# A change to a kernel

A Trainium2 kernel in raw Bass. Each change is traced through the code before it is run; then its result is given, and at the end why.

## The inputs

From the reference program:

~~~python
D_MODEL = 2048
BATCH = 1
SEQ = 256
DEPTH = 2
HEAD_DIM = 128
ATTN_WIDTH = D_MODEL // 2
N_Q_HEADS = ATTN_WIDTH // HEAD_DIM
N_KV_HEADS = max(1, N_Q_HEADS // 4)
GQA_GROUP = N_Q_HEADS // N_KV_HEADS
KV_WIDTH = N_KV_HEADS * HEAD_DIM
WINDOW = 128
BLOCK = 128
GMLP_WIDTH = D_MODEL - ATTN_WIDTH
GMLP_HEAD_DIM = 128
N_GMLP_HEADS = GMLP_WIDTH // GMLP_HEAD_DIM
CHUNK = 128
IN_WIDTH = ATTN_WIDTH + 2 * KV_WIDTH + 2 * GMLP_WIDTH
D_FF = 5632
CONV_WIDTH = 3
ROPE_THETA = 10000.0
EPS = 1e-6
MASK_VALUE = -1e30
DEPTH_2 = 1
ATTN_HEAD_DIM = 64
D_ATTN = D_MODEL // 2
N_ATTN_HEADS = D_ATTN // ATTN_HEAD_DIM
ROT_DIM = ATTN_HEAD_DIM // 4
ROPE_THETA_2 = 500000.0
DILATED_PATTERNS = ((128, 1), (512, 4), (2048, 16))
ATTN_BLOCK = 128
SSM_HEAD_DIM = 64
D_SSM = D_MODEL // 2
N_SSM_HEADS = D_SSM // SSM_HEAD_DIM
SSM_GROUPS = 4
SSM_STATE = 128
CONV_WIDTH_2 = 4
SSD_CHUNK = 128
D_CONV = D_SSM + 2 * SSM_GROUPS * SSM_STATE
DT_MIN = 1e-3
DT_MAX = 1e-1
D_MIX = D_ATTN + D_SSM
def setup_inputs(seed=0):
    out = dict(first_inputs(seed))
    for name, value in second_inputs(seed + 1).items():
        if name != "x":
            out[name + "_2"] = value
    return out
def setup_inputs(seed=0):
    import zlib
    import numpy as np
    out = dict(_drawn_inputs(seed))
    spreads = {}
    factors = {'q_norm_g': 7.435,
     'k_norm_g': 7.569,
     'sink': 8.0,
     'sgu_ln_g': 8.0,
     'sgu_ln_b': 8.0,
     'b_s': 6.525,
     'attn_out_g': 4.281,
     'sgu_out_g': 4.956,
     'norm2_g': 4.859,
     'conv_b': 8.0,
     'g_mix_2': 3.328,
     'g_q_2': 8.0,
     'g_k_2': 8.0,
     'g_attn_out_2': 6.392,
     'conv_b_2': 4.388,
     'd_skip_2': 18.049,
     'g_ssm_out_2': 6.296,
     'g_cross_2': 8.0,
     'g_mem_2': 8.0,
     'g_cq_2': 8.0,
     'g_ck_2': 8.0,
     'g_mlp_2': 12.584}
    for name, (base, spread) in spreads.items():
        noise = np.random.default_rng([zlib.crc32(name.encode()), seed]).standard_normal(out[name].shape)
        drawn = base * np.exp(spread * noise) if base else spread * noise
        out[name] = jnp.asarray(drawn.astype(out[name].dtype))
    for name, factor in factors.items():
        out[name] = (out[name] * factor).astype(out[name].dtype)
    return out
~~~

## The kernel

This version passes the check below. Parts that the changes do not touch are left out, as marked.

~~~python
import math
from contextlib import ExitStack, contextmanager
import numpy as np
import concourse.bass as bass
from concourse import mybir
F32 = mybir.dt.float32
F32R = mybir.dt.float32r
I32 = mybir.dt.int32
ALU = mybir.AluOpType
ACT = mybir.ActivationFunctionType
AX_X = mybir.AxisListType.X
P = 128
T = 256
TB = T // P
D = 2048
KC = D // P
LAYERS = 2
# ... lines 18 to 26 left out
BLOCKS1 = FF1 // 512
# ... lines 28 to 37 left out
P_IN, P_OUT, P_FF = 0, IN1, IN1 + KC
# ... lines 39 to 48 left out
E_MIX, E_QG, E_KG, E_AG, E_SG, E_CROSS, E_MEM, E_CQG, E_CKG, E_MLP = 0, 16, 17, 18, 26, 34, 50, 66, 67, 68
# ... lines 50 to 65 left out
LAYER_SUMS = 8 + 4 * BLOCKS1
# ... lines 67 to 72 left out
def build(nc, x, xT, weights, wdt, params1, params2, consts, consts1, conv_rows, ln_rows, gain_rows, mix_rows, w_s, b_s, mem, positions, out):
    ctx = ExitStack()
    with ctx:
        sem = lambda name: ctx.enter_context(nc.semaphore(name))
        place = {"at": nc.sbuf_base + (-nc.sbuf_base) % 32}
        def at(name, shape, dt, offset):
            return nc.alloc_sbuf_tensor_at(name, [P, *shape], dt, offset=offset)
# ... lines 80 to 86 left out
        xs = fixed("x_stream", [TB, D])
        AA = place["at"]
        acts = fixed("acts", [2, KC, T], F32R)
        act_hi, act_lo = acts[:, 0], acts[:, 1]
        acts_in = acts[:].rearrange("p a c t -> p c a t")
        HA = place["at"]
        h_hi = fixed("h_hi", [2, 4, T], F32R)
        h_lo = fixed("h_lo", [2, 4, T], F32R)
        AR = place["at"]
        assert place["at"] == AR
# ... lines 97 to 115 left out
        KB = 1024
        proj = arena
        actsb = at("actsb", [KC, 2, T], F32R, AR)
        actb_hi, actb_lo = actsb[:, :, 0], actsb[:, :, 1]
        cst1 = at("consts1_sb", [NJ], F32, AR + 32 * KB)
        wst = at("w_s_sb", [8, P], F32, AR + 37 * KB)
        prm1 = at("params1_sb", [LAYERS * NP1 + KC], F32, AR + 41 * KB)
        assert 4 * (LAYERS * NP1 + KC) <= KB
        gr = at("gate_tokens", [TB, 512], F32, AA)
        ur = at("up_tokens", [TB, 512], F32, AA + 4 * KB)
        prev = [at(n, [TB, 512], F32, AA + (8 + 4 * i) * KB) for i, n in enumerate(("gate_prev", "up_prev"))]
        next_ = [at(n, [TB, 512], F32, AA + (16 + 4 * i) * KB) for i, n in enumerate(("gate_next", "up_next"))]
# ... lines 128 to 133 stand in the diff
        x_fm = at("x_features", [KC, T], F32, HA)
        sq_x = at("sq_x", [KC, T], F32, AR + 16 * KB)
        wdt_sb = at("wdt_sb", [KC * SSM_HEADS], F32, HA + 4 * KB)
        wdt_hi = at("wdt_hi", [KC * SSM_HEADS + 112], F32R, HA + 5 * KB)
        wdt_lo = at("wdt_lo", [KC * SSM_HEADS + 112], F32R, HA + 6 * KB + 512)
# ... lines 139 to 141 left out
        SK = place["at"]
        fixed("side", [10, T])
        rows = [at(n, [4, 512], F32, o) for n, o in (("gate_rows", AA + 24 * KB), ("up_rows", SK))]
        pt1 = at("pt1", [TB, 4, T], F32, SK)
        kvt = at("key_value_tokens", [TB, 512], F32, AR + 42 * KB)
        qt = [at(f"query_tokens{g}", [TB, 512], F32, AR + (G1 + 4 * g) * KB) for g in range(2)]
        qr = [at(f"roped_queries{g}", [TB, 512], F32, AR + (U1 + 4 * g) * KB) for g in range(2)]
        head_sq = at("head_squares", [20, P], F32, HA)
        tables = [at("query_tables", [2, TB, P], F32, AR + 46 * KB)]
        gain_sb = at("gain_rows_sb", [4, P], F32, AR + V1 * KB)
        gv = at("gate_values", [TB, 1024], F32, AR + G1 * KB)
# ... lines 153 to 158 stand in the diff
        swapped_k = at("swapped_keys", [TB, KV_HEADS, P], F32, SK + 6 * KB)
        tables.append(at("key_tables", [2, TB, P], F32, SK + 8 * KB))
        qf2 = fixed("query_factors", [4, HEADS2 * TB])
        qf = qf2[:, :, 0:HEADS * TB]
        kf = qf2[:, :, HEADS * TB:HEADS * TB + KV_HEADS * TB]
        mix_hi = at("mix_hi", [8, T], F32R, HA)
        mix_lo = at("mix_lo", [8, T], F32R, HA + 8 * KB)
        s_ha = at("scores_h", [2, 4, 2 * T], F32, HA)
# ... lines 167 to 172 left out
        dta = at("dt_a_columns", [TB, 3, 32], F32, HA + 12 * KB)
        qk_tok = [at(f"qk_tokens{g}", [TB, 512], F32, AR + (XBC2 + 4 * g) * KB) for g in range(4)]
        qk_sq = [at(f"qk_squares{g}", [TB, 512], F32, SK + 4 * g * KB) for g in range(2)]
        rot_a = at("rotated_a", [TB, 8, 16], F32, SK + 8 * KB)
        rot_b = at("rotated_b", [TB, 8, 16], F32, SK + 9 * KB)
# ... lines 178 to 181 left out
        sq_y = at("sq_y", [8, T], F32, AR + K2 * KB)
        pt2 = at("pt2", [TB, 4, T], F32, SK)
        xdt = at("xdt", [TB, 8 * P], F32, SK)
        cv = at("conv_tmp", [2, T], F32, SK + 8 * KB)
        vt2 = at("vt2", [TB, 8 * P], F32, AR + V2 * KB)
        dec = at("decay", [2, 4, 3 * P], F32, AR + K2 * KB)
        cbm = at("cbm", [SSM_GROUPS, 3 * P], F32, AR + (XBC2 + 8) * KB)
        dtr = at("dt_rows", [4, T], F32, HA)
        mem_sb = at("mem_sb", [KC, T], F32, AR + 32 * KB)
        k_tok, q_tok = (at(n, [TB, 512], F32, AR + (32 + 4 * i) * KB) for i, n in enumerate(("key_tokens_x", "query_tokens_x")))
        k_fm, q_fm = (at(n, [4, T], F32, AR + (40 + 4 * i) * KB) for i, n in enumerate(("keys_x", "queries_x")))
        vt3 = at("vt3", [TB, 4 * P], F32, SK)
        kq_sq = at("cross_squares", [TB, 512], F32, SK + 4 * KB)
# ... lines 195 to 222 left out
        act_hi_done = sem("act_hi_done")
        act_ready = sem("act_ready")
        squares_ready = sem("squares_ready")
        x_squared = sem("x_squared")
        x_tokens_in, wdt_in, wdt_hi_done, wdt_ready = (sem(n) for n in ("x_tokens_in", "wdt_in", "wdt_hi_done", "wdt_ready"))
# ... lines 228 to 231 left out
        added = sem("added")
# ... lines 233 to 253 left out
        conv_base = sem("conv_base")
        conv_done = sem("conv_done")
        silu_done = sem("silu_done")
        h_ready = sem("h_ready")
# ... lines 258 to 263 stand in the diff
        gate_ready, gated = sem("gate_ready"), sem("gated")
        scores_ready, negmax_ready, exps_ready, shares_ready, probs_ready = (
            sem(n) for n in ("scores_ready", "negmax_ready", "exps_ready", "shares_ready", "probs_ready"))
        probsT_ready, probsT_copied, heads_ready, heads_copied = (
# ... lines 268 to 284 left out
        class Chain:
# ... lines 286 to 292 left out
            def loop(self, count, per):
                base, n = self.base, self.n
                with self.eng.Fori(0, count) as i:
                    self.base, self.n = base + n + i * per, 0
# ... lines 297 to 302 stand in the diff
            x_parts = xT.rearrange("(c p) t -> p c t", p=P)
            half = PIECE // 2
            sp.dma_start(w_raw[:, 0, 0:half], weights[0, :, 0:half]).then_inc(half_in, 16)
            sp.dma_start(x_fm[:, 0:4], x_parts[:, 0:4]).then_inc(x_in[0], 16)
# ... lines 307 to 319 left out
            for j in range(DOWN):
                sp.wait_ge(added, S_END - DOWN + j + 1)
                cols = slice(512 * j, 512 * j + 512)
                sp.dma_start(y[:, :, cols], xs[:, :, cols]).then_inc(out_done, 16)
            sp.wait_ge(out_done, 16 * DOWN)
        @block.gpsimd
        def _(pool):
# ... lines 327 to 347 left out
            pool.dma_start(xs[:], x.rearrange("(b p) d -> p b d", p=P)).then_inc(x_tokens_in, 16)
            for l in range(LAYERS):
# ... lines 350 to 353 left out
                pool.wait_ge(added, l * LAYER_SUMS + 1)
# ... lines 355 to 392 left out
            pool.wait_ge(added, S_OUT2 - 4)
            pool.dma_start(wdt_sb[:], wdt.rearrange("p c h -> p (c h)")).then_inc(wdt_in, 16)
            for n in range(4):
                pool.wait_ge(heads_copied, LAYERS * 2 + n + 1)
                add_squares(SQ0, SU0, n, proj[:, Q2 + 2 * n:Q2 + 2 * n + 2], N0 - 1)
            pool.wait_ge(act_ready, KC + LAYERS * PREPS + KC)
# ... lines 399 to 407 left out
        def _(pe):
            mm = nc.tensor.matmul
            A_IN, B_IN = (act_hi, act_lo), (actb_hi, actb_lo)
# ... lines 411 to 454 left out
            def by_pass(p, bank, chunks, ready):
                for term in range(3):
                    for c in chunks:
                        if term == 0:
                            if c == chunks[0]:
                                pe.wait_ge(*ready[0])
                            pe.wait_ge(act_hi_done, 4 * p + c + 1)
                        elif term == 1 and c == chunks[0]:
                            pe.wait_ge(*ready[1])
                        elif term == 2:
                            pe.wait_ge(act_ready, 4 * p + c + 1)
# ... lines 466 to 484 left out
            def x_quarter(j, sums, ready):
                pe.wait_ge(added, sums)
                pe.wait_ge(act_ready, ready)
                turned(4 + 2 * (j % 2), xs, j).then_inc(x_turned, 1)
# ... lines 489 to 506 left out
            def mixed(p, group, acts, ready=None):
                for q in range(2):
                    if ready is not None:
                        pe.wait_ge(act_ready, ready + 4 * q + 4)
# ... lines 511 to 533 left out
            for l in range(LAYERS):
                P0, N0, S0, A0, SU0 = l * LAYER_PIECES, l * NORMS + 1, l, l * PREPS, l * SUMMED + 1
                D0 = l * LAYER_SUMS + 1
# ... lines 537 to 604 left out
                for m in range(IN1):
# ... lines 606 to 609 left out
                    elif g == 0:
                        if l and q == 0:
                            pe.wait_ge(added, D0 - 1)
                        pe.wait_ge(act_ready, A0 + 4 * q + 4)
                    elif q == 0 and g == 1 and l:
                        pe.wait_ge(added, D0)
# ... lines 616 to 628 left out
                for j in range(4):
                    if j < 2:
                        pe.wait_ge(gate_copied, 4 * l + 3 + j)
                    else:
                        pe.wait_ge(added, D0 + j - 1)
# ... lines 634 to 638 left out
                for j in range(4):
                    pe.wait_ge(added, D0 + 3 + j)
                    p = O0 + 8 + 2 * j
                    if j == 0:
                        pe.wait_ge(act_ready, A0 + KC + 12)
                    tokens(p, p % W_SLOTS, A_IN, 0, 2 * (j % 2), True, False)
                    if j == 0:
                        pe.wait_ge(act_ready, A0 + KC + 16)
# ... lines 647 to 651 left out
                U0, H0, D1 = 2 * l * BLOCKS1, l * BLOCKS1, D0 + 8
                def half_turned(half):
                    pe.wait_ge(up_copied, U0 + 2 * BLOCKS1 - 1 + half)
                    turned(4 + 2 * half, (gr, ur)[half], 0).then_inc(halves_turned, 1)
                def step(b, par, first=False, last=False):
                    p = F0 + UP1 + (b - 1) * (UP1 + DOWN)
                    for half in range(2):
                        if first:
                            pe.wait_ge(up_copied, U0 + half + 1)
                        pe.wait_ge(added, D1 + 4 * (b - 2) + 3 + half)
# ... lines 662 to 666 left out
                    for j in range(DOWN):
                        if j < 2:
                            pe.wait_ge(up_copied, U0 + 2 * b + j + 1)
                        pe.wait_ge(added, D1 + 4 * (b - 1) + j - 1)
# ... lines 671 to 673 left out
                for half in range(2):
                    pe.wait_ge(added, D1 - 1 + half)
                    for q in range(4):
                        if half == 0:
                            pe.wait_ge(act_ready, A0 + 2 * KC + 4 * q + 4)
                        tokens(F0 + 4 * half + q, q, B_IN, 4 * q, 2 * half, q == 0, q == 3)
                        if q == 0 and half == 0:
                            x_quarter(3, D1, A0 + 2 * KC + 8)
                step(1, 1, True)
                with pe.Fori(0, (BLOCKS1 - 3) // 2) as i:
                    step(2 * i + 2, 0)
                    step(2 * i + 3, 1)
                step(BLOCKS1 - 1, 0, last=True)
                pe.wait_ge(h_split, H0 + BLOCKS1)
                D2 = D1 + 4 * (BLOCKS1 - 1)
# ... lines 689 to 696 stand in the diff
                for c in range(KC):
                    hi, lo = (w[:, c * SSM_HEADS:c * SSM_HEADS + P] for w in (wdt_hi, wdt_lo))
                    mm(ps[:, 6, 0:T], hi, act_hi[:, c], start=c == 0, stop=False)
                    mm(ps[:, 6, 0:T], hi, act_lo[:, c], start=False, stop=False)
                    last = mm(ps[:, 6, 0:T], lo, act_hi[:, c], start=False, stop=c == KC - 1)
# ... lines 702 to 721 left out
            def qk_turned2(g):
                pe.wait_ge(heads_roped, LAYERS * 3 + g + 1)
# ... lines 724 to 731 left out
            def head_scores2(n):
                pe.wait_ge(qk_features, LAYERS * 3 + 2 * (n // 2) + 2)
# ... lines 734 to 754 left out
            def probs_transposed2(n):
                pe.wait_ge(negmax_ready, B0 + 2 * (n // 2) + 2)
                if n == 0:
                    pe.wait_ge(qk_features, LAYERS * 3 + 4)
# ... lines 759 to 864 left out
            for m in range(IN2):
# ... lines 866 to 875 left out
                else:
                    if g == 0:
                        if q == 0:
                            pe.wait_ge(added, S_OUT2 - 1)
                        pe.wait_ge(act_ready, A0 + 4 * q + 4)
                    elif q == 0:
                        if g == 1:
                            pe.wait_ge(added, S_OUT2)
# ... lines 884 to 889 left out
            for j in range(4):
                if j < 2:
                    pe.wait_ge(acc_free, W_END + 2 + 2 * j)
                else:
                    pe.wait_ge(added, S_OUT2 + j - 1)
# ... lines 895 to 901 left out
            for j in range(4):
                pe.wait_ge(added, S_OUT2 + 3 + j)
                mixed(P_OUT2 + 8 + 2 * j, j, A_IN, A0 + KC + 8 if j == 0 else None)
            pe.wait_ge(added, S_CO - 1)
            for q in range(4):
                pe.wait_ge(act_ready, A0 + 2 * KC + 4 * q + 4)
# ... lines 908 to 916 left out
            for q in range(4):
                pe.wait_ge(act_ready, A0 + 3 * KC + 4 * q + 4)
                if q == 3:
                    pe.wait_ge(heads_roped, LAYERS * 3 + 5)
# ... lines 921 to 925 left out
            def cross_scores():
                pe.wait_ge(qk_features, LAYERS * 3 + 6)
# ... lines 928 to 952 left out
            for j in range(4):
                if j >= 2:
                    pe.wait_ge(added, S_CO + j - 1)
# ... lines 956 to 976 left out
            def step2(b, par, first=False):
# ... lines 978 to 987 left out
                for j in range(DOWN):
                    pe.wait_ge(added, S_FF2 + 4 * (b - 1) + j - 1)
                    tokens(p + UP2 + j, j, (h_hi[:, 1 - par], h_lo[:, 1 - par]), 0, 2 * (j % 2))
            pe.wait_ge(added, S_FF2 - 1)
            for q in range(4):
                pe.wait_ge(act_ready, A0 + 4 * KC + 4 * q + 4)
# ... lines 994 to 1001 left out
            for j in range(4):
                pe.wait_ge(added, S_END - 6 + j + 1)
                tokens(PIECES - DOWN + j, j, (h_hi[:, 1], h_lo[:, 1]), 0, 2 * (j % 2))
        @block.scalar
        def _(act):
            A = nc.scalar.activation
            step = Chain(act, act_step)
            def split(p, s):
                act.wait_ge(raw_in[s], 4 * (p - s) + 16)
                A(w_hi[:, s], w_raw[:, s], ACT.Identity).then_inc(hi_done, 1)
            def rounded(dst, src, gain):
                return A(dst, src, ACT.Identity, scale=gain)
# ... lines 1014 to 1016 left out
            def prep(dst, src, cols, gains):
                for c in cols:
                    rounded(dst[:, c], src[:, c], gains(c)).then_inc(act_hi_done, 1)
# ... lines 1020 to 1029 left out
            def softmax_scaled(n, s, buf, causal=False):
                act.wait_ge(shares_ready, n + 1)
                for i in range(4):
                    for b in range(TB):
                        tile = s[:, i, keys_of(b, causal)]
                        last = A(tile, tile, ACT.Identity, scale=buf[:, 5, 2 * i + b:2 * i + b + 1])
                last.then_inc(probs_ready, 1)
            def copy_probs(n, bank, dst):
                act.wait_ge(probsT_ready, n + 1)
                A(dst[:], psb(bank, 8), ACT.Identity).then_inc(probsT_copied, 1)
            def copy_heads(n, bank, dst, chunks):
                act.wait_ge(heads_ready, n + 1)
                A(dst, psb(bank, chunks), ACT.Identity).then_inc(heads_copied, 1)
            def x_squared(n, j, sums):
                act.wait_ge(added, sums)
                for b in range(TB):
                    k = 8 * n + 2 * j + b
                    if k:
                        act.wait_ge(x_squares, k)
                    A(x_sq, xs[:, b, 512 * j:512 * j + 512], ACT.Square, accum_out=sst[:, b, j:j + 1]).then_inc(x_squares, 1)
            def x_hi(n, j, dst, gains):
                act.wait_ge(x_turned, n + j + 1)
# ... lines 1052 to 1057 stand in the diff
            half = PIECE // 2
            act.dma_start(prm1[:, 0:KC], params1[:, 0:KC]).then_inc(gains_in, 16)
            act.wait_ge(half_in, 16)
            A(w_hi[:, 0, 0:half], w_raw[:, 0, 0:half], ACT.Identity).then_inc(half_hi, 1)
            act.wait_ge(gains_in, 16)
            first_gain = lambda c: prm1[:, C_N1 + c:C_N1 + c + 1]
            for j in range(4):
                act.wait_ge(x_in[j], 16)
                prep(act_hi, x_fm, range(4 * j, 4 * j + 4), first_gain)
                if j == 0:
                    act.wait_ge(raw_in[0], 16)
                    A(w_hi[:, 0, half:], w_raw[:, 0, half:], ACT.Identity).then_inc(hi_done, 1)
                elif j == 1:
                    act.wait_ge(second_half_in, 16)
                    A(w_hi[:, 1, 0:half], w_raw[:, 1, 0:half], ACT.Identity).then_inc(half_hi, 1)
                    act.wait_ge(raw_in[1], 16)
                    A(w_hi[:, 1, half:], w_raw[:, 1, half:], ACT.Identity).then_inc(hi_done, 1)
                else:
                    split(j, j)
            for j in range(4):
                A(sq_x[:, 4 * j:4 * j + 4], x_fm[:, 4 * j:4 * j + 4], ACT.Square).then_inc(first_squares, 1)
            def tick(p, s):
# ... lines 1080 to 1086 stand in the diff
                    act.wait_ge(acc_done, P0 + 4 * g + 4)
                    act.wait_ge(x_factors, 2 * l + 1)
                    for b in range(TB):
                        A((kvt, *qt)[g][:, b], ps[:, 2 * g + b, :], ACT.Identity, scale=r_x[:, b:b + 1])
# ... lines 1091 to 1103 left out
                def features_copied(g):
                    act.wait_ge(qk_turned, 3 * l + g + 1)
                    dst, bank, n = ((K1, 6, 2), (Q1, 6, 4), (Q1 + 4, 4, 4))[g]
                    A(proj[:, dst:dst + n], psb(bank, n), ACT.Identity).then_inc(qk_features, 1)
# ... lines 1108 to 1129 left out
                def sgu_hi():
                    act.wait_ge(acc_done, P0 + IN1)
                    act.wait_ge(sgu_turned, l + 1)
                    for c in range(8):
                        src = ps[:, 4 + c // 2, c % 2 * T:(c % 2 + 1) * T]
                        rounded(act_hi[:, c], src, g1(C_SG + c)).then_inc(act_hi_done, 1)
# ... lines 1136 to 1138 left out
                def attention_hi(cs):
                    act.wait_ge(heads_copied, l * 2 + 2)
                    for c in cs:
                        rounded(mix_hi[:, c], proj[:, Q1 + c], g1(C_AG + c)).then_inc(act_hi_done, 1)
# ... lines 1143 to 1215 left out
                F0, U0, H0, T0, D1 = P0 + P_FF, 2 * l * BLOCKS1, l * BLOCKS1, l * (BLOCKS1 - 1), D0 + 8
# ... lines 1217 to 1238 left out
                def hidden_moved(b, quads):
                    if quads[0] == 0:
                        act.wait_ge(up_turned, T0 + b + 1)
                    blocks = gs[:].rearrange("p a t -> p (a t)").rearrange("p (b c f) -> p c b f", b=TB, c=4)
                    places = hf[:].rearrange("p c (b t) -> p c b t", b=TB)
# ... lines 1244 to 1249 left out
                def hidden_hi(b, par):
                    act.wait_ge(h_moved, T0 + b + 1)
                    A(h_hi[:, par], hf[:], ACT.Identity).then_inc(h_hi_done, 1)
                def last_hidden_hi():
                    act.wait_ge(h_ready, H0 + BLOCKS1)
                    A(h_hi[:, 0], hm[:], ACT.Identity).then_inc(h_hi_done, 1)
# ... lines 1256 to 1283 left out
                x_squared(2 * l, 3, D1)
                tick(F0 + 1, 1)
                x_hi(X0, 3, actb_hi, ffn_gain)
# ... lines 1287 to 1295 left out
                with act.Fori(0, (BLOCKS1 - 3) // 2) as i:
                    step1(2 * i + 2, 0)
                    step1(2 * i + 3, 1)
                step1(BLOCKS1 - 1, 0, last=True)
# ... lines 1300 to 1312 stand in the diff
            def softplus_parts():
                act.wait_ge(softplus_in, 1)
                step(A(dtr[0:16, 1], dtr[0:16, 1], ACT.Exp))
                step(A(prm2[0:16, NP2:NP2 + 1], prm2[0:16, E_ALOG:E_ALOG + 1], ACT.Exp))
                A(dtr[0:16, 1], dtr[0:16, 1], ACT.Ln, bias=1.0).then_inc(softplus_out, 1)
            def group_copied(g):
                act.wait_ge(acc_done, P_IN2 + 4 * g + 4)
                act.wait_ge(x_factors, 2 * LAYERS + 1)
                for b in range(TB):
# ... lines 1322 to 1325 left out
                    last = A(dst, src, ACT.Identity, scale=r_x[:, b:b + 1])
# ... lines 1327 to 1329 left out
            def qk_root(g):
                act.wait_ge(head_ms, LAYERS * 3 + g + 1)
                f = (kf2, qf2)[g % 2]
                A(by_block(f[:, 1], g), by_block(f[:, 0], g), ACT.Sqrt).then_inc(head_root, 1)
            def features_copied2(g):
                act.wait_ge(qk_turned, LAYERS * 3 + g + 1)
                dst = (K2, Q2)[g % 2] + 4 * (g // 2)
                A(proj[:, dst:dst + 4], psb(6 - 2 * (g % 2), 4), ACT.Identity,
                  scale=e((E_KG, E_QG)[g % 2])).then_inc(qk_features, 1)
            def conv_last_tap(c):
# ... lines 1340 to 1342 left out
                A(cv[:, c % 2], proj[:, XBC2 + c], ACT.Identity, scale=e(E_CONV + 5 * c + 3),
# ... lines 1344 to 1353 left out
            def attention_hi2(cs):
                act.wait_ge(heads_copied, B0 + 4)
                act.wait_ge(probsT_ready, B0 + 4)
                for c in cs:
                    rounded(mix_hi[:, c], proj[:, Q2 + c], e(E_AG + c)).then_inc(act_hi_done, 1)
            exps2 = lambda n: softmax_exps(B0 + n, s_ha[:, (n + 1) % 2], soft[:, n % 2], causal=True)
            scaled2 = lambda n: softmax_scaled(B0 + n, s_ha[:, (n + 1) % 2], soft[:, n % 2], True)
            def probs2(n):
                act.wait_ge(probsT_ready, B0 + n + 1)
                A(pt2[:, 0], psb(4, 4), ACT.Identity)
                A(pt2[:, 1, :, P:T], psb(6, 4)[:, :, P:T], ACT.Identity).then_inc(probsT_copied, 1)
# ... lines 1365 to 1435 left out
            A(wdt_hi[:, 256:], wdt_sb[:, 0:112], ACT.Identity).then_inc(wdt_hi_done, 1)
# ... lines 1437 to 1457 left out
            for c in range(8):
                if c % 2 == 0:
                    act.wait_ge(mixed_ready, c // 2 + 1)
                rounded(act_hi[:, c], y2[:, c], e(E_SG + c)).then_inc(act_hi_done, 1)
            def memory_input(m):
                rounded(actb_hi[:, m], mem_sb[:, m], e(E_MEM + m)).then_inc(act_hi_done, 1)
# ... lines 1464 to 1471 left out
            cross_gain = lambda c: e(E_CROSS + c)
            def cross_copied(k):
                act.wait_ge(acc_done, (P_KV, P_CQ)[k] + 4)
                act.wait_ge(*((mem_factor, 1), (x_factors, 2 * LAYERS + 2))[k])
                r = (r_m, r_x)[k]
                for b in range(TB):
                    last = A((k_tok, q_tok)[k][:, b], ps[:, 2 * k + b, :], ACT.Identity, scale=r[:, b:b + 1])
                last.then_inc(mix_copied, 1)
            def cross_squared(k):
                act.wait_ge(mix_copied, 7 + k)
                act.wait_ge(head_ms, LAYERS * 3 + 4 + k)
                A(kq_sq[:], (k_tok, q_tok)[k][:], ACT.Square).then_inc(squares_ready, 1)
            def cross_root(k):
                act.wait_ge(head_ms, LAYERS * 3 + 5 + k)
                f = (kf2, qf2)[k]
                A(f[:, 1, 0:8], f[:, 0, 0:8], ACT.Sqrt).then_inc(head_root, 1)
            def cross_features(k):
                act.wait_ge(qk_turned, LAYERS * 3 + 5 + k)
                if k == 0:
                    act.wait_ge(gains_ready, 1)
                    A(k_fm[:], psb(6, 4), ACT.Identity, scale=e(NP2)).then_inc(qk_features, 1)
                else:
                    A(q_fm[:], psb(4, 4), ACT.Identity).then_inc(qk_features, 1)
            def value_copied(kb):
                A(vt3[:, kb], ps[:, kb, :], ACT.Identity, scale=r_m[:, kb:kb + 1]).then_inc(vt_copied, 1)
            tick(P_KV, 0)
            x_squared(4, 3, S_CO)
# ... lines 1499 to 1510 stand in the diff
            tick(P_CQ + 1, 1)
            cross_root(0)
            tick(P_CQ + 2, 2)
# ... lines 1514 to 1530 left out
            for i, hs in enumerate((slice(0, 2), slice(2, 3), slice(3, 4))):
                act.wait_ge(heads_ready, B0 + 5 + i)
                A(act_hi[:, hs], ps[:, 4:8, 0:T][:, hs], ACT.Identity).then_inc(co_hi_done, 1)
            H0 = LAYERS * BLOCKS1
            mlp_gain = lambda c: e(E_MLP + c)
            tick(P_CO, 0)
            tick(P_CO + 1, 1)
# ... lines 1538 to 1547 stand in the diff
                for t in range(TB):
                    last = A(gr[:, t], ps[:, t, :], ACT.Relu)
                last.then_inc(up_copied, 1)
            def first_squared():
# ... lines 1552 to 1554 left out
            def low_copied(b, p):
                act.wait_ge(acc_done, p)
                act.wait_ge(relu_squared, b)
                A(uf[:], ps[:, 4:8, T:2 * T], ACT.Identity).then_inc(up_copied, 1)
            def hidden2(b, par):
                act.wait_ge(relu_squared, b + 1)
                A(h_hi[:, par], hm[:], ACT.Identity).then_inc(h_hi_done, 1)
# ... lines 1562 to 1582 left out
        def _(dve):
            V = nc.vector
            tt, stt, ts = V.tensor_tensor, V.scalar_tensor_tensor, V.tensor_scalar
            step = Chain(dve, dve_step)
            hi_of = lambda ap: ap.bitcast(F32)
            def split(p, s):
                dve.wait_ge(hi_done, p + 1)
                tt(w_lo[:, s], w_raw[:, s], hi_of(w_hi[:, s]), ALU.subtract).then_inc(w_ready, 1)
            def inverse_root(k, o, y, dim, rows=slice(0, P), bufs=(ms, root, tmp)):
# ... lines 1592 to 1595 left out
                step(V.reciprocal(y[rows], root[rows]))
                step(stt(tmp[rows], y[rows], -0.5, y[rows], ALU.mult, ALU.mult))
                step(tt(tmp[rows], tmp[rows], ms[rows], ALU.mult))
                return stt(y[rows], tmp[rows], 1.5, y[rows], ALU.add, ALU.mult)
            def prep(k0, dst, src, cols, gains):
                for i, c in enumerate(cols):
                    dve.wait_ge(act_hi_done, k0 + i + 1)
                    stt(dst[1][:, c], src(c), gains(c), hi_of(dst[0][:, c]), ALU.mult, ALU.subtract).then_inc(act_ready, 1)
            A_IN, B_IN = (act_hi, act_lo), (actb_hi, actb_lo)
            def x_lo(k0, j, dst, gains):
                for c in range(4):
                    if c % 2 == 0:
                        dve.wait_ge(act_hi_done, k0 + 4 * j + c + 2)
# ... lines 1609 to 1614 stand in the diff
                ts(tk[:, 0, 0:2], tk[:, 2, 0:2], 1.0 / D, EPS, ALU.mult, ALU.add).then_inc(x_ms, 1)
            def x_inverse(n):
                dve.wait_ge(x_root, n + 1)
                step(V.reciprocal(r_x, tk[:, 1, 0:2]))
                step(stt(tk[:, 2, 0:2], r_x, -0.5, r_x, ALU.mult, ALU.mult))
                step(tt(tk[:, 2, 0:2], tk[:, 2, 0:2], tk[:, 0, 0:2], ALU.mult))
                stt(r_x, tk[:, 2, 0:2], 1.5, r_x, ALU.add, ALU.mult).then_inc(x_factors, 1)
# ... lines 1622 to 1626 left out
            def x_row(k, dst):
                dve.wait_ge(row_ready, k + 1)
                V.tensor_copy(dst, ps[:, 7, 0:T]).then_inc(row_copied, 1)
# ... lines 1630 to 1637 left out
            def halves_scaled(p, w, s, dst):
# ... lines 1639 to 1642 left out
                step(V.tensor_reduce(both[:], ps[:, s, :].rearrange("p (a t) -> p t a", a=2), AX_X, ALU.add))
                tt(dst, both[:], rstd, ALU.mult).then_inc(acc_free, 1)
            def add_scaled(p, j, r):
                dve.wait_ge(acc_done, p + 1)
                for b in range(TB):
                    dst = xs[:, b, 512 * j:512 * j + 512]
                    last = stt(dst, ps[:, 2 * (j % 2) + b, :], r[:, b:b + 1], dst, ALU.mult, ALU.add)
                last.then_inc(added, 1)
            def add_plain(p, j):
                dve.wait_ge(acc_done, p + 1)
                dst, bank = xs[:, :, 512 * j:512 * j + 512], 2 * (j % 2)
                tt(dst, dst, ps[:, bank:bank + 2, :], ALU.add).then_inc(added, 1)
# ... lines 1655 to 1677 left out
            def softmax_norm(n, buf, sink=False):
# ... lines 1679 to 1681 left out
                V.reciprocal(buf[:, 5], buf[:, 1]).then_inc(shares_ready, 1)
            def tick(p, s):
                split(p + AHEAD, (s + AHEAD) % W_SLOTS)
            V.memset(tmp[:], 0.0).then_inc(zeros_ready, 1)
            for bank in range(4):
                V.memset(soft[:, 0, bank, 0:1], 0.0).then_inc(acc_free, 1)
            V.memset(soft[:, 1, 0, 0:1], 0.0).then_inc(added, 1)
            half = PIECE // 2
            dve.wait_ge(half_hi, 1)
            tt(w_lo[:, 0, 0:half], w_raw[:, 0, 0:half], hi_of(w_hi[:, 0, 0:half]), ALU.subtract).then_inc(half_ready, 1)
            dve.wait_ge(gains_in, 16)
            first_gain = lambda c: prm1[:, C_N1 + c:C_N1 + c + 1]
            for j in range(4):
                dve.wait_ge(x_in[j], 16)
                prep(4 * j, A_IN, lambda c: x_fm[:, c], range(4 * j, 4 * j + 4), first_gain)
                if j == 0:
                    dve.wait_ge(hi_done, 1)
                    tt(w_lo[:, 0, half:], w_raw[:, 0, half:], hi_of(w_hi[:, 0, half:]), ALU.subtract).then_inc(w_ready, 1)
                elif j == 1:
                    dve.wait_ge(half_hi, 2)
                    tt(w_lo[:, 1, 0:half], w_raw[:, 1, 0:half], hi_of(w_hi[:, 1, 0:half]), ALU.subtract).then_inc(half_ready, 1)
                    dve.wait_ge(hi_done, 2)
                    tt(w_lo[:, 1, half:], w_raw[:, 1, half:], hi_of(w_hi[:, 1, half:]), ALU.subtract).then_inc(w_ready, 1)
# ... lines 1705 to 1710 left out
            for l in range(LAYERS):
                P0, N0, A0, M0 = l * LAYER_PIECES, l * NORMS + 1, l * PREPS, l * NP1
                D0 = l * LAYER_SUMS + 1
                g1 = lambda col, n=1: prm1[:, M0 + col:M0 + col + n]
                next_gain = lambda c: prm1[:, (l + 1) * NP1 + C_N1 + c:(l + 1) * NP1 + C_N1 + c + 1]
# ... lines 1716 to 1791 left out
                def sgu_lo():
                    for c in range(8):
                        if c % 2 == 0:
                            dve.wait_ge(act_hi_done, A0 + KC + 8 + c + 2)
                        src = ps[:, 4 + c // 2, c % 2 * T:(c % 2 + 1) * T]
                        stt(act_lo[:, c], src, g1(C_SG + c), hi_of(act_hi[:, c]), ALU.mult, ALU.subtract).then_inc(act_ready, 1)
# ... lines 1798 to 1800 left out
                def attention_lo(cs):
                    for c in cs:
                        dve.wait_ge(act_hi_done, A0 + KC + c + 1)
                        stt(mix_lo[:, c], proj[:, Q1 + c], g1(C_AG + c), hi_of(mix_hi[:, c]), ALU.mult,
                            ALU.subtract).then_inc(act_ready, 1)
# ... lines 1806 to 1813 left out
                def copy_first_probs():
                    dve.wait_ge(probsT_ready, 2 * l + 1)
                    V.tensor_copy(pt1[:].rearrange("p a b t -> p (a b) t"), psb(4, 8)).then_inc(probsT_copied, 1)
# ... lines 1817 to 1883 left out
                F0, U0, H0, T0, D1 = P0 + P_FF, 2 * l * BLOCKS1, l * BLOCKS1, l * (BLOCKS1 - 1), D0 + 8
# ... lines 1885 to 1909 left out
                def hidden_lo(b, par):
                    dve.wait_ge(h_hi_done, H0 + b + 1)
                    tt(h_lo[:, par], hf[:], hi_of(h_hi[:, par]), ALU.subtract).then_inc(h_split, 1)
# ... lines 1913 to 1924 left out
                def last_hidden():
                    dve.wait_ge(conv_done, U0 + 2 * BLOCKS1)
                    dve.wait_ge(silu_done, H0 + BLOCKS1)
                    tt(hm[:], gs[:], ua[:], ALU.mult).then_inc(h_ready, 1)
                def last_hidden_lo():
                    dve.wait_ge(h_hi_done, H0 + BLOCKS1)
                    tt(h_lo[:, 0], hm[:], hi_of(h_hi[:, 0]), ALU.subtract).then_inc(h_split, 1)
# ... lines 1932 to 1961 left out
                x_lo(A0 + 2 * KC, 3, B_IN, ffn_gain)
# ... lines 1963 to 1968 left out
                with step.loop((BLOCKS1 - 3) // 2, 12) as i:
                    step1(2 * i + 2, 0)
                    step1(2 * i + 3, 1)
                step1(BLOCKS1 - 1, 0, last=True)
# ... lines 1973 to 1981 stand in the diff
                x_mean(2 * l + 1)
                x_lo(A0 + 3 * KC, 3, A_IN, next_gain)
                x_inverse(2 * l + 1)
                if l == LAYERS - 1:
                    x_diagonal(2 * l + 1)
            N0, A0, B0 = LAYERS * NORMS + 1, LAYERS * PREPS, LAYERS * 2
            e = lambda col: prm2[:, col:col + 1]
            dve.wait_ge(wdt_hi_done, 1)
            tt(wdt_lo[:, 0:256], wdt_sb[:], hi_of(wdt_hi[:, 0:256]), ALU.subtract)
            tt(wdt_lo[:, 256:], wdt_sb[:, 0:112], hi_of(wdt_hi[:, 256:]), ALU.subtract).then_inc(wdt_ready, 1)
            r16 = slice(0, 16)
            factor_of = lambda n, i, b: qf2[:, 3, b * HEADS2 + 4 * n + i:b * HEADS2 + 4 * n + i + 1]
            def rotation_angles():
                dve.wait_ge(positions_in, 32)
                token = lambda ap: ap.rearrange("p (b d) -> p b d", b=TB)
                step(V.tensor_copy(sst[:, :, 0], pos_sb[:]))
# ... lines 1998 to 2002 left out
                for part in TWO_PI:
                    step(stt(ang[:, 2], ang[:, 3], -part, ang[:, 2], ALU.mult, ALU.add))
                step(ts(ang[:, 2], ang[:, 2], PI32, -PI32, ALU.min, ALU.max))
                V.tensor_copy(ang[:, 1], ang[:, 2]).then_inc(angles_ready, 1)
                step(ts(ang[:, 3], ang[:, 2], math.pi / 2, 2 * math.pi, ALU.is_gt, ALU.mult))
                step(ts(ang[:, 2], ang[:, 2], math.pi / 2, None, ALU.add))
                step(tt(ang[:, 2], ang[:, 2], ang[:, 3], ALU.subtract))
# ... lines 2010 to 2026 left out
            def qk_factors(g):
                ms, root, tmp, y = (by_block((kf2, qf2)[g % 2][:, i], g) for i in range(4))
                dve.wait_ge(head_root, LAYERS * 3 + g + 1)
# ... lines 2030 to 2051 left out
            def biased_steps():
# ... lines 2053 to 2055 left out
                stt(dtr[r16, 1], dtf[r16], -1.0, dtf[r16], ALU.mult, ALU.min).then_inc(softplus_in, 1)
# ... lines 2057 to 2060 left out
            def steps_copied():
# ... lines 2062 to 2067 left out
                V.tensor_copy(dta[:, :, :, 0:16], dtt[:, 1][:, :, None, :].to_broadcast([P, TB, 3, 16])).then_inc(dtt_copied, 1)
            def running_copied():
                dve.wait_ge(a_ready, 1)
                V.tensor_copy(arow[0:96], ps[0:96, 5, 0:T]).then_inc(a_copied, 1)
            def running_split():
# ... lines 2073 to 2080 left out
                V.tensor_copy(a_terms[rows], dtf[rows]).then_inc(terms_ready, 1)
# ... lines 2082 to 2099 left out
            def attention_lo2(cs):
                for c in cs:
                    dve.wait_ge(act_hi_done, A0 + KC + c + 1)
                    stt(mix_lo[:, c], proj[:, Q2 + c], e(E_AG + c), hi_of(mix_hi[:, c]), ALU.mult,
                        ALU.subtract).then_inc(act_ready, 1)
# ... lines 2105 to 2248 left out
            cross_gain = lambda c: e(E_CROSS + c)
# ... lines 2250 to 2267 left out
            def cross_factors(k):
                ms, root, tmp, y = ((kf2, qf2)[k][:, i, 0:8] for i in range(4))
                dve.wait_ge(head_root, LAYERS * 3 + 5 + k)
# ... lines 2271 to 2291 left out
            for i, hs in enumerate((slice(0, 2), slice(2, 3), slice(3, 4))):
                dve.wait_ge(co_hi_done, i + 1)
                tt(act_lo[:, hs], ps[:, 4:8, 0:T][:, hs], hi_of(act_hi[:, hs]), ALU.subtract).then_inc(co_ready, 1)
            H0 = LAYERS * BLOCKS1
            mlp_gain = lambda c: e(E_MLP + c)
# ... lines 2297 to 2307 left out
            def hidden_lo2(b, par):
                dve.wait_ge(h_hi_done, H0 + b + 1)
                tt(h_lo[:, par], hm[:], hi_of(h_hi[:, par]), ALU.subtract).then_inc(h_split, 1)
# ... lines 2311 to 2313 left out
            def relu_square(b):
                dve.wait_ge(up_summed, b)
                stt(hm[:], uf[:], 0.0, uf[:], ALU.max, ALU.mult).then_inc(relu_squared, 1)
# ... lines 2317 to 2396 left out
    at = 0
# ... lines 2398 to 2463 left out
~~~

## The check

Each version is built for the chip and then run in the instruction-level simulator with its race detector on. The run must end, and the outputs must be finite and agree with the reference within bounds. A version can fail by a data race, a semaphore race, a deadlock, NaN or inf, wrong values, a read of memory that it has not written, or a refusal by the build. The simulator fills memory that was never written with NaN and refuses most reads of bytes that still belong to an earlier tile.

## Change 1, to the kernel above

~~~diff
--- before.py
+++ after.py
@@ -128,6 +128,7 @@
         ga = at("gate_conv", [4, T], F32, AA + 8 * KB)
         ua = at("up_conv", [4, T], F32, AA + 12 * KB)
         hm = at("hidden", [4, T], F32, AA + 16 * KB)
+        xf = [at(f"x_columns{j}", [4, T], F32, HA + (4 + 8 * j) * KB) for j in range(2)]
         hf = at("hidden_features", [4, T], F32, AR + 42 * KB)
         gs = at("gate_silu", [4, T], F32, SQ)
         uf = at("up_features", [4, T], F32, AA)
@@ -153,6 +154,7 @@
         gu = at("gate_units", [TB, 1024], F32, AR + U1 * KB)
         ln_gain = at("ln_gain_rows", [1024], F32, AR + K1 * KB)
         ln_bias = at("ln_bias_rows", [1024], F32, AR + 28 * KB)
+        xb = at("x_blocks", [2, TB, 512], F32, SK)
         gsm = fixed("gate_sums", [4, TB])
         swapped = at("swapped", [TB, 4, P], F32, SK)
         kr = at("roped_keys", [TB, KV_HEADS, P], F32, SK + 4 * KB)
@@ -258,6 +260,7 @@
         h_hi_done = sem("h_hi_done")
         h_split = sem("h_split")
         h_moved = sem("h_moved")
+        x_blocks, x_carried_a, x_carried_v = sem("x_blocks"), sem("x_carried_a"), sem("x_carried_v")
         vt_first, vt_copied, mem_factor = sem("vt_first"), sem("vt_copied"), sem("mem_factor")
         mix_copied = sem("mix_copied")
         vn_ready = sem("vn_ready")
@@ -297,6 +300,11 @@
                     yield i
                     assert self.n == per, (self.n, per)
                 self.base, self.n = base, n + count * per
+        def x_squares_of(j, q, m):
+            blocks = xb[:, j].rearrange("p b (c f) -> p c b f", c=4)
+            places = xf[j][:].rearrange("p c (b t) -> p c b t", b=TB)
+            return (places[32 * m:32 * m + 32, :, :, 32 * q:32 * q + 32],
+                    blocks[32 * q:32 * q + 32, :, :, 32 * m:32 * m + 32])
         block = ctx.enter_context(nc.Block())
         @block.sync
         def _(sp):
@@ -689,8 +697,8 @@
                 for j in range(DOWN):
                     pe.wait_ge(added, D2 + j - 1)
                     tokens(P0 + LAYER_PIECES - DOWN + j, j, (h_hi[:, 0], h_lo[:, 0]), 0, 2 * (j % 2))
-                    if j:
-                        x_quarter(j - 1, D2 + j, A0 + 3 * KC + 4 * max(j - 2, 0))
+                    if j == 3:
+                        x_quarter(2, D2 + 3, A0 + 3 * KC + 4)
             N0, S0, A0, B0, SU0 = LAYERS * NORMS + 1, 0, LAYERS * PREPS, LAYERS * 2, LAYERS * SUMMED + 1
             def dt_products():
                 pe.wait_ge(wdt_ready, 1)
@@ -1052,6 +1060,17 @@
                 for c in range(4):
                     src = ps[:, 4 + 2 * (j % 2) + c // 2, c % 2 * T:(c % 2 + 1) * T]
                     rounded(dst[:, 4 * j + c], src, gains(4 * j + c)).then_inc(act_hi_done, 1)
+            def x_carried(k, j):
+                act.wait_ge(x_blocks, k + 1)
+                for q in range(2):
+                    for m in range(4):
+                        last = A(*x_squares_of(j, q, m), ACT.Identity)
+                last.then_inc(x_carried_a, 1)
+            def x_hi_carried(k, j, dst, gains):
+                act.wait_ge(x_carried_a, k + 1)
+                act.wait_ge(x_carried_v, k + 1)
+                for c in range(4):
+                    rounded(dst[:, 4 * j + c], xf[j][:, c], gains(4 * j + c)).then_inc(act_hi_done, 1)
             def x_root_of(n):
                 act.wait_ge(x_ms, n + 1)
                 A(tk[:, 1, 0:2], tk[:, 0, 0:2], ACT.Sqrt).then_inc(x_root, 1)
@@ -1080,7 +1099,7 @@
                 split(p + AHEAD, (s + AHEAD) % W_SLOTS)
             for l in range(LAYERS):
                 P0, N0, A0, M0 = l * LAYER_PIECES, l * NORMS + 1, l * PREPS, l * NP1
-                D0, X0 = l * LAYER_SUMS + 1, 8 * l
+                D0, X0 = l * LAYER_SUMS + 1, 6 * l
                 g1 = lambda col, n=1: prm1[:, M0 + col:M0 + col + n]
                 next_gain = lambda c: prm1[:, (l + 1) * NP1 + C_N1 + c:(l + 1) * NP1 + C_N1 + c + 1]
                 def tokens_copied(g):
@@ -1300,13 +1319,19 @@
                 D2, P2 = D1 + 4 * (BLOCKS1 - 1), P0 + LAYER_PIECES
                 tick(P2 - 4, 0)
                 tick(P2 - 3, 1)
+                x_carried(2 * l, 0)
                 x_squared(2 * l + 1, 0, D2 + 1)
                 for j in range(2, 5):
                     tick(P2 - 4 + j, j % 4)
-                    x_hi(X0 + 4, j - 2, act_hi, next_gain)
+                    if j < 4:
+                        x_hi_carried(2 * l + j - 2, j - 2, act_hi, next_gain)
+                    else:
+                        x_hi(X0 + 2, 2, act_hi, next_gain)
+                    if j == 2:
+                        x_carried(2 * l + 1, 1)
                     x_squared(2 * l + 1, j - 1, D2 + j)
                 tick(P2 + 1, 1)
-                x_hi(X0 + 4, 3, act_hi, next_gain)
+                x_hi(X0 + 2, 3, act_hi, next_gain)
                 x_root_of(2 * l + 1)
             N0, A0, B0 = LAYERS * NORMS + 1, LAYERS * PREPS, LAYERS * 2
             e = lambda col: prm2[:, col:col + 1]
@@ -1499,12 +1524,12 @@
             tick(P_KV + 1, 1)
             root_of(N0 + 2, dst=tk[:, 1, 4:6], src=tk[:, 0, 4:6])
             tick(P_KV + 2, 2)
-            x_hi(16, 0, act_hi, cross_gain)
-            x_hi(16, 1, act_hi, cross_gain)
+            x_hi(6 * LAYERS, 0, act_hi, cross_gain)
+            x_hi(6 * LAYERS, 1, act_hi, cross_gain)
             x_root_of(4)
             tick(P_KV + 3, 3)
-            x_hi(16, 2, act_hi, cross_gain)
-            x_hi(16, 3, act_hi, cross_gain)
+            x_hi(6 * LAYERS, 2, act_hi, cross_gain)
+            x_hi(6 * LAYERS, 3, act_hi, cross_gain)
             tick(P_CQ, 0)
             cross_copied(0)
             cross_squared(0)
@@ -1538,10 +1563,10 @@
             x_squared(5, 0, S_CO + 1)
             for j in range(2, 5):
                 tick(P_CO + j, j % 4)
-                x_hi(20, j - 2, actb_hi, mlp_gain)
+                x_hi(6 * LAYERS + 4, j - 2, actb_hi, mlp_gain)
                 x_squared(5, j - 1, S_CO + j)
             tick(P_FF2 + 1, 1)
-            x_hi(20, 3, actb_hi, mlp_gain)
+            x_hi(6 * LAYERS + 4, 3, actb_hi, mlp_gain)
             x_root_of(5)
             def first_relu():
                 act.wait_ge(acc_done, P_FF2 + 4)
@@ -1609,6 +1634,20 @@
                     src = ps[:, 4 + 2 * (j % 2) + c // 2, c % 2 * T:(c % 2 + 1) * T]
                     m = 4 * j + c
                     stt(dst[1][:, m], src, gains(m), hi_of(dst[0][:, m]), ALU.mult, ALU.subtract).then_inc(act_ready, 1)
+            def x_in_blocks(j, sums):
+                dve.wait_ge(added, sums)
+                V.transpose(xb[:, j], xs[:, :, 512 * j:512 * j + 512]).then_inc(x_blocks, 1)
+            def x_carried(k, j):
+                dve.wait_ge(x_blocks, k + 1)
+                for q in range(2, 4):
+                    for m in range(4):
+                        last = V.tensor_copy(*x_squares_of(j, q, m))
+                last.then_inc(x_carried_v, 1)
+            def x_lo_carried(k0, j, dst, gains):
+                for c in range(4):
+                    m = 4 * j + c
+                    dve.wait_ge(act_hi_done, k0 + m + 1)
+                    stt(dst[1][:, m], xf[j][:, c], gains(m), hi_of(dst[0][:, m]), ALU.mult, ALU.subtract).then_inc(act_ready, 1)
             def x_mean(n):
                 dve.wait_ge(x_squares, 8 * n + 8)
                 step(V.tensor_reduce(tk[:, 2, 0:2], sst[:], AX_X, ALU.add))
@@ -1973,9 +2012,13 @@
                 P2 = P0 + LAYER_PIECES
                 for j in range(4):
                     add_plain(P2 - 4 + j, j)
+                    if j < 2:
+                        x_in_blocks(j, D1 + 4 * (BLOCKS1 - 1) + j + 1)
                     tick(P2 - 4 + j, j)
-                    if j >= 2:
-                        x_lo(A0 + 3 * KC, j - 2, A_IN, next_gain)
+                    if j < 2:
+                        x_carried(2 * l + j, j)
+                    else:
+                        x_lo_carried(A0 + 3 * KC, j - 2, A_IN, next_gain)
                 tick(P2, 0)
                 x_lo(A0 + 3 * KC, 2, A_IN, next_gain)
                 tick(P2 + 1, 1)
~~~

### Trace

1. The diff in order.
- `xf[0]`, `xf[1]`: two [4, T] fp32 tiles at HA + 4 KB and HA + 12 KB.
- `xb`: [2, TB, 512] fp32 at SK.
- Three semaphores: `x_blocks`, `x_carried_a`, `x_carried_v`.
- `x_squares_of(j, q, m)`: a 32-partition destination in `xf[j]` and its source in `xb[:, j]`.
- PE: the end of each layer keeps only `x_quarter(2, D2 + 3, A0 + 3 * KC + 4)`, where it had quarters 0, 1 and 2.
- ACT: `x_carried` and `x_hi_carried` are added; `X0` becomes 6 * l; the later bases 16 and 20 become 12 and 16.
- DVE: `x_in_blocks`, `x_carried` and `x_lo_carried` are added and called for quarters 0 and 1.

2. `x_turned` counts. Before, a layer turned 8 quarters, two sets of four. Two are removed, which leaves 6. In layer 0 the first set brings the count to 4. Quarters 2 and 3 of the second set need 5 and 6, and `x_hi(X0 + 2, 2, ...)` waits for 0+2+2+1 = 5 while `x_hi(X0 + 2, 3, ...)` waits for 6. Layer 1 has X0 = 6 and waits for 11 and 12. After the layers, `x_hi(6 * LAYERS, 0, ...)` waits for 13, and the last set has base 16. All agree.

3. Is there a cycle at the end of a layer? With `BLOCKS1` = 5632/512 = 11, D1 = D0 + 8 and D2 = D1 + 40. In layer 0, D0 = 1, D1 = 9, D2 = 49.
- PE j=0 waits for `added` 48, and its `acc_done` lets DVE run `add_plain(P2 - 4, 0)`, so `added` = 50.
- `x_in_blocks(0, 50)` is then met and `x_blocks` = 1. ACT and DVE carry, and both carried semaphores reach 1.
- `x_hi_carried(0, 0)` passes. DVE carries quarter 1 in trip j=1, where `x_blocks` = 2, and ACT does it after its first high part.
- DVE at j=2 adds, then takes the low parts of quarter 0, so `act_ready` gains 4. PE issues `tokens` for j=3 before `x_quarter(2, ...)` waits for that gain and for `added` 52.
No wait depends on a later instruction of its own chain.

4. Is the transposed data placed correctly? A DVE transpose works in 32×32 blocks. After it, partition 32q+i, block b, column 128c+32m+f holds token 128b+32q+f, feature 128c+32m+i. The destination is partition 32m+i, chunk c, block b, column 32q+f. That is x by features. ACT covers q = 0, 1 and DVE covers q = 2, 3, each with m = 0..3, so all sixteen squares are written. The layout closes.

5. Are the operands legal? Each copy has one input of 32 partitions and free shape [4, 2, 32] on both sides. Starts are 0, 32, 64 or 96. The transpose input and output are both in SBUF and fp32. Only single-input instructions are added on DVE for the move. In `stt(dst[1][:, m], xf[j][:, c], ...)` all inputs start at partition 0. Nothing illegal appears.

6. Does `xf` meet live hidden data? `h_hi` is [2, 4, T] at HA, 8 KB, and `h_lo` follows at HA + 8 KB. So `xf[0]` is exactly `h_hi[:, 1]` and `xf[1]` exactly `h_lo[:, 1]`. The final products read `(h_hi[:, 0], h_lo[:, 0])`. The half with index 1 belonged to block 9, whose products precede the final ones on PE. The Trainium skill's TensorE page says matmuls complete in program order, and DVE's `add_plain(P2 - 4, 0)` waits for the first final piece. So block 9's reads are over before `x_blocks` moves. This closes.

7. Is anything else kept at HA + 4 KB at that time? The tile list gives `wdt_sb = at("wdt_sb", [KC * SSM_HEADS], F32, HA + 4 * KB)`. `SSM_HEADS` is 1024/64 = 16, so it is 256 floats, 1 KB: HA + 4 KB to HA + 5 KB, on all partitions. `xf[0]` covers HA + 4 KB to HA + 8 KB. Its chunk 0 is the same 1024 bytes as `wdt_sb`.

8. When is `wdt_sb` written? Pool runs `pool.wait_ge(added, S_OUT2 - 4)` and then `pool.dma_start(wdt_sb[:], ...).then_inc(wdt_in, 16)`. The definition of `S_OUT2` is left out, but its uses mirror those of D0: `pe.wait_ge(added, S_OUT2 - 1)` stands where a layer has `D0 - 1`, and `S_OUT2 + j - 1` where a layer has `D0 + j - 1`. With `LAYER_SUMS` = 8 + 44 = 52, S_OUT2 = 2·52 + 1 = 105. The DMA may start at `added` = 101. For l=1, D0 = 53, D1 = 61, D2 = 101. So the DMA starts once block 9's sums are in, before any of the last four sums. That was suitable while the index-1 half of `h_hi` was dead.

9. When is `xf[0]` written for l=1? DVE adds the first of the last four sums, so `added` = 102, transposes and raises `x_blocks` to 3. ACT `x_carried(2, 0)` and DVE `x_carried(2, 0)` wait for 3 and write `xf[0]`. The printed calls carry no condition on l, so layer 1 does this too.

10. Does anything order the two? Pool's DMA waits for 101, which `xf[0]`'s writes do not follow or precede through any wait on `wdt_in`. The added functions wait only on `x_blocks`, `x_carried_a`, `x_carried_v` and `act_hi_done`. The consumer of `wdt_in`, next to `A(wdt_hi[:, 256:], wdt_sb[:, 0:112], ...)`, stands after the layer loop on ACT; its exact wait line is left out. A DMA is complete only when its semaphore has its full increment, as the Trainium skill's DMA page states, and here nobody takes that before writing. So the DMA write and the ACT and DVE writes of the same bytes are unordered.

11. Values point the same way. If the DMA lands first, the carried x overwrites `wdt_sb`, and the split into `wdt_hi` takes x instead of the dt weights. If it lands late, `xf[0]` chunk 0 is damaged before `x_hi_carried` reads it. No schedule serves both unless the DMA lands after the last low-part read.

12. The other places, briefly. `wdt_hi` and `wdt_lo` at HA + 5 KB to about HA + 8 KB also lie on `xf[0]`, but the DVE writes of `wdt_lo` come after the loop. ACT's writes of `wdt_hi` are mostly in left-out lines. `xb` takes 8 KB of the 10 KB `side`, over `up_rows`; the loads of those rows are left out.

13. Weighing. Counts, layout and progress close. The certain fault is the `wdt_sb` DMA against the `xf[0]` writes in layer 1, with no ordering wait. The race detector should report it before a comparison of values, so the forecast is a data race.

Verdict before the run: it fails with a data race (chance of passing: 4 in 100).

### Result

The version failed with a data race.

~~~text
RaceCondition: Single-core race (core 0)
WRITE(x_columns0_85) without proper synchronization with prior op WRITE(wdt_sb_92) that updates wdt_in to 16, but this WRITE only waited on wdt_in >= 0. The prior op is SDMA packets on SWDGE queue 0 (qPoolDynamic) engines 0,1,2,3,4,5,6,7,8,9,10,11,12,13,14,15 (#217 on engine 0).
Prior Instruction I-577 :  PL DMACopy wait:S[added]>=101 out=[dt.float32@wdt_sb_92_set:[[256, 128], [1, 256]]] in=[dt.float32@in_wdt_set:[[256, 128], [1, 256]]] queue=qPoolDynamic mode=Copy oob_is_err=True cce_op=AluOpType.bypass single_packet=False ant_dge_precooked=False  update:S[wdt_in]+=16
Current Instruction I-14336 : DVE TensorCopy wait:S[x_blocks]>=3 out=[dt.float32@x_columns0_85_set+64:[[1024, 32], [128, 8], [1, 32]]] in=[dt.float32@x_blocks_111_set+131072:[[2048, 32], [128, 4], [512, 2], [1, 32]]] 
~~~

## Trying a fix

Step 10 found it: I-577, Pool's DMA into `wdt_sb`, waits only for `added` 101, while I-14336, DVE's copy into `xf[0]` at `x_blocks` 3, has taken nothing from `wdt_in`. The repair must hold the DMA until layer 1's `x_lo_carried` has last read `xf[0]`.

~~~diff
--- before.py
+++ after.py
@@ -399,5 +399,5 @@
                         rows_of(b + 1, 0)
             N0, SQ0, SU0 = LAYERS * NORMS + 1, LAYERS * SQUARED, LAYERS * SUMMED + 1
-            pool.wait_ge(added, S_OUT2 - 4)
+            pool.wait_ge(act_ready, (LAYERS - 1) * PREPS + 3 * KC + 4)
             pool.dma_start(wdt_sb[:], wdt.rearrange("p c h -> p (c h)")).then_inc(wdt_in, 16)
             for n in range(4):
~~~

The new count is the one layer 1's `x_quarter(2, ...)` waits for: four low parts of quarter 0 done, each after both carries and ACT's high part. It implies the old 101. None of the printed producers waits for `wdt_in`, so no cycle appears, and a late `wdt_in` also orders the `wdt_hi` writes if ACT waits for it. Left-out tiles over `xf[1]` or `xb` could still hide a second race; a pass is more likely. Chance of passing: 77 in 100.

The patched version passed the check.

The run confirms that the count in the new wait closes the race; it was not run on a chip. The patch cures the fault: the load now starts after the last read of `xf[0]`, and the whole change stays. It gives up the load's early start: quarter 0's low parts follow `added` 104, where 101 was enough before. The word "must" in the try is too strong. Only chunk 0 of `xf[0]` shares bytes with `wdt_sb`, so for this load a count smaller by three, the low part of chunk 0, would already give the order; and placing `xf[0]` on bytes free at that time would be another mend.

## Why change 1 failed

The deciding rule, from the Trainium skill's DMA page, is that of the semaphore's values only the full increment, not an intermediate one, shows landed data, so two writers of the same bytes need an order: for instance, the later one waits for the earlier DMA's semaphore, or the DMA is issued after the last use of the other data there.

Before the change, the index-1 half of `h_hi` was dead once block 9's products were done, so the load met nothing there.

A chip could be harmed (not run). An early load is overwritten by x before it is split; a late one can spoil chunk 0.

The trace in hindsight. The forecast of the trace was right. Steps 7 to 10 decided it.

One sentence of step 10 is false: the added functions do not wait only on `x_blocks`, `x_carried_a`, `x_carried_v` and `act_hi_done`, since `x_in_blocks` also has `dve.wait_ge(added, sums)`. That wait does not show that the load has landed, so the step's conclusion stands.

Step 8 inferred S_OUT2 = 105 from its uses, because the definition is left out; `added>=101` confirms it. Step 10 left the ACT wait on `wdt_in` open; the message shows `wdt_in >= 0` for the DVE copy. Step 11 named the order that serves both tiles, the load after the low-part read; for the shared bytes that is the read of chunk 0, and the patched version waits for all four low parts.

Step 12 left open `xb` over `up_rows` and `wdt_hi` over `xf[0]`. The patched version keeps these placements and passes, so the simulator finds no fault there once the load is held back.

To carry over. When a new tile is laid over a buffer whose last readers are done, list every other tile at those bytes and find the earliest moment each is loaded. A DMA gated on the old buffer's death may already be in flight; hold it until the new tile's last read of the shared bytes, or place the new tile elsewhere, or, where the loaded data is no longer needed, order the new tile's writes after the load's completion and its last reader.
